# A change to a kernel

A Trainium2 kernel in raw Bass. Each change is traced through the code before it is run; then its result is given, and at the end why.

## The inputs

From the reference program:

~~~python
D_MODEL = 1024
BATCH = 1
SEQ = 128
DEPTH = 1
DEC_BATCH = 1
DEC_SEQ = 256
PAST_LEN = 128
GRID_W = 64
D_CONV = D_MODEL
D_RNN = D_MODEL
N_RNN_HEADS = 8
RNN_HEAD_DIM = D_RNN // N_RNN_HEADS
CONV_MIX_W = 3
CONV_MIX_LEFT = 1
RNN_CONV_W = 4
RNN_CONV_LEFT = 2
RG_C = 8.0
N_GROUPS = 4
EXPERTS_PER_GROUP = 8
N_EXPERTS = N_GROUPS * EXPERTS_PER_GROUP
TOP_K = 2
D_EXPERT = 512
EPS = 1e-6
D_IN = 3 * D_CONV + 2 * D_RNN + 2 * D_MODEL
IN_SPLITS = (D_CONV, 2 * D_CONV, 3 * D_CONV, 3 * D_CONV + D_RNN, 3 * D_CONV + 2 * D_RNN,
             3 * D_CONV + 2 * D_RNN + D_MODEL)
F32 = jnp.float32
kernel_name = 'hybrid_conv_rglru_hmoe_diffusion_step'
~~~

The reference program's inputs, by name, type and shape:

~~~text
x_prompt: float32 [1, 128, 1024]
x_sample: float32 [1, 256, 1024]
state_rnn: float32 [1, 1, 2, 1024]
c: float32 [1, 1024]
c_ctx: float32 [1024]
w_ada: float32 [1, 1024, 6144]
b_ada: float32 [1, 6144]
g_norm1: float32 [1, 1024]
g_norm2: float32 [1, 1024]
w_in: float32 [1, 1024, 7168]
conv_w: float32 [1, 3, 1024]
w_conv_out: float32 [1, 1024, 1024]
rnn_conv_w: float32 [1, 4, 1024]
rnn_conv_b: float32 [1, 1024]
w_gate_a: float32 [1, 2, 8, 128, 128]
b_gate_a: float32 [1, 2, 1024]
w_gate_x: float32 [1, 2, 8, 128, 128]
b_gate_x: float32 [1, 2, 1024]
lam: float32 [1, 2, 1024]
w_rnn_out: float32 [1, 1024, 1024]
w_o: float32 [1, 1024, 1024]
w_router_group: float32 [1, 1024, 4]
b_router_group: float32 [1, 4]
w_router_expert: float32 [1, 1024, 32]
b_router_expert: float32 [1, 32]
w1: float32 [1, 32, 1024, 512]
w3: float32 [1, 32, 1024, 512]
w2: float32 [1, 32, 512, 1024]
g_final: float32 [1024]
~~~

## The kernel

This version passes the check below. Parts that the changes do not touch are left out, as marked.

~~~python
from contextlib import ExitStack
import concourse.bass as bass
from concourse import mybir
F32 = mybir.dt.float32
F32R = mybir.dt.float32r
U32 = mybir.dt.uint32
I32 = mybir.dt.int32
ALU = mybir.AluOpType
ACT = mybir.ActivationFunctionType
AX_X = mybir.AxisListType.X
P = 128
EPS = 1e-6
RG_C = 8.0
GRID_W = 64
def layer_program(nc, x_prompt, x_sample, state_rnn, c, c_ctx, w_ada, b_ada, g_norm1, g_norm2, w_in,
# ... lines 16 to 18 left out
    D = w_o.shape[1]
    NP_TOK = x_prompt.shape[1]
    NS_TOK = x_sample.shape[1]
    T = NP_TOK + NS_TOK
    TT = T // P
    KD = D // P
    NG = w_router_group.shape[2]
    NE = w_router_expert.shape[2]
    EG = NE // NG
    FE = w1.shape[3]
    JF = FE // P
    assert NP_TOK == P and D == 1024 and FE == 512 and NS_TOK % GRID_W == 0
    CW = 512
    CT = CW // P
    SLOTS = 4
    MSLOTS = 6
    SUBS = 3
    QUART = KD * CW // 4
    BANKS = 6
    GAP = 3
    S0 = NP_TOK + GAP
    TG = S0 + NS_TOK
    ROWS = NS_TOK // GRID_W
    CG = 1 + NP_TOK + 1 + ROWS * (GRID_W + 1)
    CAP = 80
    OB = 4
    OC = (T - CAP) // OB
    OT = OB * OC
    assert CAP + OT == T
# ... lines 48 to 54 stand in the diff
    ada_v = w_ada[0].rearrange("(k p) n -> p k n", p=P)
    win_v = w_in[0].rearrange("(k p) n -> p k n", p=P)
    wco_v = w_conv_out[0].rearrange("(k p) n -> p k n", p=P)
    wro_v = w_rnn_out[0].rearrange("(k p) n -> p k n", p=P)
# ... lines 59 to 63 left out
    stream, chunks = [], []
    def add_chunk(kind, half):
        chunks.append((kind, half))
        for m in range(CT):
            stream.append((kind, CT * half + m))
    def add_gates(b):
        for h in (2 * b, 2 * b + 1):
            for d in range(2):
                for x in range(2):
                    stream.append(("gate", h, d, x))
    W_IN = [("xr", 0), 0, ("xr", 1), 1, ("c", 0), ("v", 0), 2, ("g", 0), ("c", 1), 3, ("b", 0), ("v", 1),
# ... lines 75 to 92 stand in the diff
        stream += [("wo", t, 0), ("wo", t, 1)]
        if t >= 1:
            stream += [("h2T", t - 1, 0), ("h2T", t - 1, 1), ("route", t - 1)]
    stream += [("h2T", TT - 1, 0), ("h2T", TT - 1, 1), ("route", TT - 1)]
    stream += [("rank", t) for t in range(TT)] + [("count",), ("list",)]
    N_OF = {s: n for n, s in enumerate(stream)}
    C_OF = {s: n for n, s in enumerate(chunks)}
# ... lines 100 to 102 left out
    with ExitStack() as ctx:
        def sb(name, shape, dt=F32):
            return ctx.enter_context(nc.sbuf_tensor(name, shape, dt))
        def sem(name):
            return ctx.enter_context(nc.semaphore(name))
# ... lines 108 to 122 left out
        h_hl = over("h_hl", "ra", [P, 2, KD, T], F32R)
# ... lines 124 to 127 left out
        hs_hl = over("hs_hl", "gw", [P, 2, KD, T], F32R)
        assert MHL + CHUNK <= sizes["ra"] and 8 * KD * T <= sizes["gw"] + sizes["cp"]
        xcy = over("xcy", "xcy", [P, KD * TG])
# ... lines 131 to 133 left out
        subs = over("subs", "sub", [P, SUBS, 2, QUART], F32R)
        oh = sb("oh", [P, 2 * TT * 2 * NE + TT * NE + TT * 2 * CAP])
        pT = sb("pT", [P, NPAR])
        ident = sb("ident", [P, P])
        ones = sb("ones", [P, P])
        before = sb("before", [P, P])
# ... lines 140 to 149 stand in the diff
        stat = sb("stat", [P, 3, 3, TT])
        wr = sb("wr", [P, KD, NG + NE])
        br = sb("br", [P, NG + NE])
        lg = sb("lg", [P, TT, 8])
        rt = sb("rt", [P, TT, 64])
        rti = sb("rti", [P, TT, 16], U32)
        rank = sb("rank", [P, TT, 2])
        wts = sb("wts", [P, TT, 2])
        slot_f = sb("slot_f", [P, TT, 2])
        slot_u = sb("slot_u", [P, TT, 2], U32)
        main_w = sb("main_w", [P, TT, 2])
        lists = sb("lists", [CAP, NE], U32)
        idx = [sb(f"idx{s}", [CAP, 1], U32) for s in range(2)]
        cmax = sb("cmax", [P, 1])
# ... lines 164 to 169 stand in the diff
        pick = oh[:, 0:n_oh].rearrange("p (t k e) -> p t k e", t=TT, k=2)
        tok_oh = oh[:, n_oh:2 * n_oh].rearrange("p (t k e) -> p t k e", t=TT, k=2)
        both = oh[:, 2 * n_oh:2 * n_oh + TT * NE].rearrange("p (t e) -> p t e", t=TT)
# ... lines 173 to 176 left out
        G1, A2, B2 = mod_sb[:, 0], mod_sb[:, 1], mod_sb[:, 2]
        x_rows = hg[:, :].rearrange("p (t d) -> p t d", t=TT)
        xc = xcy[:, :].rearrange("p (k t) -> p k t", k=KD)
        ya_in = xcy[:, 0:KD * T].rearrange("p (k t) -> p k t", k=KD)
# ... lines 181 to 187 left out
        SA = lru[:, 0:KD * T].rearrange("p (k t) -> p k t", k=KD)
        SB = lru[:, KD * T:2 * KD * T].rearrange("p (k t) -> p k t", k=KD)
        cpad = cp[:, 0:4 * CG].rearrange("p (m t) -> p m t", m=4)
        ycv = cp[:, 4 * CG:].rearrange("p (m t) -> p m t", m=4)
        G2 = cp[:, 0:2 * D].rearrange("p (c d) -> p c d", c=2)
        gfin = cp[:, 2 * D:3 * D]
        gtmp = xrp[:, :, 0:T]
# ... lines 195 to 201 stand in the diff
        h2 = xcy[:, 0:2 * D].rearrange("p (b d) -> p b d", b=2)
        h2T = xcy[:, 2 * D:3 * D].rearrange("p (k t) -> p k t", k=KD)
        row_junk = lru[:, KD * T:KD * T + D]
        xg = xcy[:, 0:2 * D].rearrange("p (b d) -> p b d", b=2)
        y_sb = lru[:, 0:2 * D].rearrange("p (b d) -> p b d", b=2)
        xgT = lru[:, 2 * D:2 * D + 2 * KD * CAP].rearrange("p (b k t) -> p b k t", b=2, k=KD)
# ... lines 208 to 219 left out
        o_rows = ring[:, 1, 0:2 * D].rearrange("p (b d) -> p b d", b=2)
        o_junk = ring[:, 1, 2 * D:3 * D]
        landed = [sem(f"chunk_landed{s}") for s in range(MSLOTS)]
        hi_ready = sem("hi_ready")
# ... lines 224 to 229 stand in the diff
        x_in = sem("x_in")
        x_again = sem("x_rows_again")
        gate_w_in = sem("gate_w_in")
        router_in = sem("router_in")
        consts = sem("consts")
# ... lines 235 to 240 left out
        xs_ready = sem("xs_ready")
# ... lines 242 to 244 left out
        ya_split = sem("ya_split")
        hs_split = sem("hs_split")
# ... lines 247 to 252 left out
        root_done = sem("gate_roots")
        batch_done = sem("scans_done")
        c_ready = sem("c_ready")
# ... lines 256 to 265 stand in the diff
        h2_out = [sem(f"h2_out{t}") for t in range(TT)]
        tops_ready = sem("tops_ready")
        texp_ready = sem("top_exps_ready")
# ... lines 269 to 317 left out
        def wait_tile(eng, name):
            eng.wait_ge(tile_done, N_OF[name] + 1)
        def wait_read(eng, name):
            n = N_OF[name]
            eng.wait_ge(bank_free[n % BANKS], n // BANKS + 1)
        def quarter_of(kind, tile_):
# ... lines 324 to 334 stand in the diff
            if q in VQ:
                eng.wait_ge(lo_v, VQ.index(q) + 1)
            else:
                eng.wait_ge(lo_p, PQ.index(q) + 1)
        def write_lo(eng, q, done):
            src, pair = quarter(q)
            eng.wait_ge(hi_ready, q + 1)
            eng.tensor_tensor(pair[:, 1], src, pair[:, 0].bitcast(F32), ALU.subtract).then_inc(done, 1)
        def wait_chunk(eng, n):
            eng.wait_ge(landed[n % SLOTS], 16 * (n // SLOTS + 1))
        def wait_chunk_used(eng, n):
            if n < NSPLIT:
                wait_split(eng, 4 * n + 3)
            else:
                wait_tile(eng, ("wo", TT - 1, chunks[n][1]))
# ... lines 350 to 357 left out
        def slot_k(n):
            return ring[:, n % SLOTS, :].rearrange("p (k n) -> p k n", k=KD)
# ... lines 360 to 365 left out
        def _(eng):
            for n, (kind, half) in enumerate(chunks):
                if n >= SLOTS:
                    wait_chunk_used(eng, n - SLOTS)
                eng.dma_start(slot_k(n), chunk_src(kind, half)).then_inc(landed[n % SLOTS], 16)
            def load_pair(i, first):
                for s in range(2):
                    for m, (src, used) in enumerate(((w1_v, up_done), (w3_v, gate_done), (w2_v, down_done))):
# ... lines 374 to 376 left out
                        elif q == 2:
                            wait_tile(eng, ("yb", KD - 1))
# ... lines 379 to 382 left out
                        dst = moe_slots[q]
                        if m == 2:
                            dst = dst.rearrange("p (j n) -> p j n", j=JF)
# ... lines 386 to 467 left out
        def _(eng):
            def open_tile(name):
                n = N_OF[name]
                if n >= BANKS:
                    eng.wait_ge(bank_free[n % BANKS], n // BANKS)
                return bank[n % BANKS]
            def transpose_params(j, rows):
                ps = open_tile(("par", j))
                eng.wait_ge(params_in[j], 16 * (7 if j == 0 else 6))
                eng.transpose(ps[:, 0:rows], par_rows[0:rows, j, :], ident[0:rows, 0:rows])\
                    .then_inc(tile_done, 1)
            def transpose_x(k):
                ps = open_tile(("xT", k))
# ... lines 481 to 497 stand in the diff
                    q = quarter_of(kind, CT * half + m)
                    _, pair = quarter(q)
                    wait_split(eng, q)
                    for k in range(KD):
                        if ready is not None and m == 0:
                            eng.wait_ge(ready, k + 1)
                        eng.matmul(ps[:, 0:T], pair[:, 1, k, :], x[:, 0, k, :], start=(k == 0), stop=False)
                        eng.matmul(ps[:, 0:T], pair[:, 0, k, :], x[:, 1, k, :], start=False, stop=False)
                        mm = eng.matmul(ps[:, 0:T], pair[:, 0, k, :], x[:, 0, k, :],
                                        start=False, stop=(k == KD - 1))
                    mm.then_inc(tile_done, 1)
            def gates(b):
                for h in (2 * b, 2 * b + 1):
                    eng.wait_ge(xc_ready, h + 1)
                    for d in range(2):
                        for x in range(2):
                            ps = open_tile(("gate", h, d, x))
                            eng.matmul(ps[:, 0:TG], gw[:, x, d, h, :], xc[:, h, :],
                                       start=True, stop=True).then_inc(tile_done, 1)
            eng.wait_ge(consts, 6)
            transpose_params(0, NPA)
            transpose_params(1, NPAR - NPA)
            eng.wait_ge(xs_ready, TT)
# ... lines 521 to 528 stand in the diff
                        eng.wait_ge(gate_w_in, 64)
# ... lines 530 to 548 stand in the diff
                    n = C_OF[("wo", half)]
                    wait_chunk(eng, n)
                    for k in range(KD):
                        if t == 0 and half == 0:
                            eng.wait_ge(merged_ready, k + 1)
                        mm = eng.matmul(ps[:, :], SA[:, k, t * P:(t + 1) * P], slot_k(n)[:, k, :],
                                        start=(k == 0), stop=(k == KD - 1))
                    mm.then_inc(tile_done, 1)
            def route(t):
                for half in range(2):
# ... lines 559 to 561 left out
                    for m in range(4):
                        k = 4 * half + m
                        mm = eng.transpose(ps[:, m * P:(m + 1) * P], h2[:, t % 2, k * P:(k + 1) * P],
                                           ident[:, :])
                    mm.then_inc(tile_done, 1)
# ... lines 567 to 570 left out
                for k in range(KD):
                    mm = eng.matmul(ps[:, 0:NG + NE], h2T[:, k, :], wr[:, k, :],
                                    start=(k == 0), stop=(k == KD - 1))
                mm.then_inc(tile_done, 1)
# ... lines 575 to 579 left out
            for t in range(TT):
# ... lines 581 to 584 left out
                eng.matmul(ps[:, 0:NE], before[:, :], both[:, t, :], start=(t == 0), stop=True)\
                    .then_inc(tile_done, 1)
            ps = open_tile(("count",))
            for t in range(TT):
                mm = eng.matmul(ps[:, 0:NE], ones[:, :], both[:, t, :], start=(t == 0), stop=(t == TT - 1))
            mm.then_inc(tile_done, 1)
            ps = open_tile(("list",))
            eng.wait_ge(onehots_ready, TT)
            for t in range(TT):
                for k in range(2):
                    mm = eng.matmul(ps[0:CAP, 0:NE], rank_oh[:, t, k, :], tok_oh[:, t, k, :],
# ... lines 596 to 600 left out
            def transpose_rows(e, s, land):
                eng.wait_ge(xg_in[s], land)
                rows = xg[0:CAP, s, :].rearrange("t (p k) -> t k p", k=KD)
                for k in range(KD):
                    b, m = k // 4, k % 4
                    mm = eng.transpose(bank[b][:, m * CAP:(m + 1) * CAP], rows[:, k, :],
                                       ident[0:CAP, 0:CAP])
                mm.then_inc(xg_used, 1)
            def expert(i, s, first, last):
# ... lines 610 to 612 left out
                for m, (b, done) in enumerate(((2, up_done), (3, gate_done))):
# ... lines 614 to 616 left out
                    for j in range(JF):
                        for k in range(KD):
                            mm = eng.matmul(bank[b][:, j * CAP:(j + 1) * CAP],
# ... lines 620 to 631 left out
                for half in range(2):
                    for j in range(JF):
                        mm = eng.matmul(bank[4 + half][0:CAP, :], z[:, s, j * CAP:(j + 1) * CAP],
# ... lines 635 to 647 left out
            with eng.If(most > CAP):
                eng.wait_ge(y_a, NE)
                eng.wait_ge(y_v, NE)
                for b in range(OB):
                    for t in range(TT):
                        for k in range(2):
                            eng.wait_ge(o_onehot, (b * TT + t) * 2 + k + 1)
                            mm = eng.matmul(bank[0][0:OC, b * NE:(b + 1) * NE],
# ... lines 656 to 659 left out
                with eng.Fori(0, NE) as e:
                    eng.wait_ge(o_xg_in, e * (16 * OB) + 16 * OB)
                    for b in range(OB):
                        rows = oxg[0:OC, b, :].rearrange("t (p k) -> t k p", k=KD)
                        eng.wait_ge(o_xgT, e * (2 * OB) + 2 * b + 1)
                        for k in range(KD):
                            mm = eng.transpose(bank[k // 4][:, (k % 4) * OC:(k % 4 + 1) * OC],
                                               rows[:, k, :], ident[0:OC, 0:OC])
                        mm.then_inc(o_trans, 1)
# ... lines 669 to 671 left out
                    for j in range(JF):
                        eng.wait_ge(o_z, e * JF + j + 1)
                        for m in range(2):
                            w = ring[:, m, :].rearrange("p (k n) -> p k n", k=KD)
                            for k in range(KD):
                                mm = eng.matmul(bank[2 + m][:, 0:OT], w[:, k, j * P:(j + 1) * P],
                                                oxgT[:, k, :], start=(k == 0), stop=(k == KD - 1))
                            mm.then_inc(o_prod, 1)
# ... lines 680 to 682 left out
                    for b in range(OB):
                        eng.wait_ge(o_y, e * (2 * OB) + 2 * b + 1)
                        for half in range(2):
                            for j in range(JF):
                                mm = eng.matmul(bank[4 + half][0:OC, :], oz[:, j, b * OC:(b + 1) * OC],
                                                w[:, j, half * 512:(half + 1) * 512],
                                                start=(j == 0), stop=(j == JF - 1))
                        mm.then_inc(o_down, 1)
        @block.scalar
        def _(eng):
            steps = [0]
            def then(ins):
                ins.then_inc(step_a, 1)
                steps[0] += 1
                eng.wait_ge(step_a, steps[0])
            def tile(name):
                n = N_OF[name]
                eng.wait_ge(tile_done, n + 1)
                return bank[n % BANKS], bank_free[n % BANKS]
            fed = [0]
            def feed(last_q):
                while fed[0] <= min(last_q, 4 * NSPLIT - 1):
                    q = fed[0]
                    src, pair = quarter(q)
# ... lines 707 to 715 stand in the diff
                eng.dma_start(dst, src).then_inc(sem_, 16)
            a, b = par_rows[:, 0, :], par_rows[:, 1, :]
            rows_of(a[BADA:48, :], b_ada[0].rearrange("(r p) -> r p", p=P), params_in[0])
# ... lines 719 to 755 left out
            eng.activation(cvec[:, :, :], pT[:, CCTX:CCTX + 2 * KD].rearrange("p (c k) -> p k c", c=2),
                           ACT.Silu).then_inc(cvec_ready, 1)
            eng.wait_ge(cvec_ready, 1)
            eng.activation(cst[:, :, 0:2], cvec[:, :, :], ACT.Copy).then_inc(cvec_ready, 1)
            for k in range(KD):
                ps, free = tile(("xT", k))
# ... lines 762 to 769 stand in the diff
            eng.wait_ge(pads_zero, 2)
            def copy_xr(h):
                ps, free = tile(("xr", h))
                if h >= 2:
                    eng.wait_ge(xc_ready, h - 1)
                eng.activation(xrp[:, h % 2, 2:2 + NP_TOK], ps[:, 0:NP_TOK], ACT.Copy)
# ... lines 776 to 778 left out
            def gate_sigmoids(b):
                if b >= 1:
                    eng.wait_ge(batch_done, b)
                for h in (2 * b, 2 * b + 1):
                    for d in range(2):
                        for x, (dst, bias) in enumerate(((r_b, BGA), (i_b, BGX))):
                            ps, free = tile(("gate", h, d, x))
                            col = bias + d * KD + h
                            eng.activation(dst[:, d, h % 2, :], ps[:, 0:TG], ACT.Sigmoid,
                                           bias=pT[:, col:col + 1]).then_inc(free, 1)
            def gate_exps(b):
                for h in (2 * b, 2 * b + 1):
                    for d in range(2):
                        for x in range(2):
                            n = N_OF[("gate", h, d, x)]
                            eng.wait_ge(bank_free[n % BANKS], n // BANKS + 1)
                if b == 0:
                    eng.wait_ge(rate_ready, 1)
                for h in (2 * b, 2 * b + 1):
                    for d in range(2):
                        col = d * KD + h
                        eng.activation(a_b[:, d, h % 2, :], r_b[:, d, h % 2, :], ACT.Exp,
                                       scale=rate[:, 0, col:col + 1]).then_inc(exp_done, 1)
                for h in (2 * b, 2 * b + 1):
                    for d in range(2):
                        col = d * KD + h
                        eng.activation(r_b[:, d, h % 2, :], r_b[:, d, h % 2, :], ACT.Tanh,
                                       scale=rate[:, 1, col:col + 1]).then_inc(exp_done, 1)
# ... lines 807 to 819 left out
            def gelus(half):
                for m in range(CT):
# ... lines 822 to 827 left out
                    eng.activation(gtmp[:, k % 2, :], ps[:, 0:T], ACT.Gelu_apprx_tanh).then_inc(free, 1)
                    feed_behind("g", k)
            def follow(kind, half):
                for m in range(CT):
                    feed_behind(kind, CT * half + m)
# ... lines 833 to 862 left out
            for kind, dst in (("ma", SA), ("mb", SB)):
                for k in range(KD):
                    ps, free = tile((kind, k))
                    eng.activation(dst[:, k, :], ps[:, 0:T], ACT.Sigmoid).then_inc(free, 1)
                    feed_behind(kind, k)
                    if kind == "mb":
                        eng.wait_ge(hg_ready, KD)
                        eng.activation(hs_hl[:, 0, k, :], hs[:, k, :], ACT.Copy).then_inc(act_hi, 1)
# ... lines 871 to 905 stand in the diff
                    if half == 0 and t >= 1:
                        wait_tile(eng, ("route", t - 1))
                    eng.activation(h2T[:, 4 * half:4 * half + 4, :].rearrange("p k t -> p (k t)"),
                                   ps[:, :], ACT.Copy).then_inc(free, 1)
# ... lines 910 to 930 left out
            def transposed(e, s):
                eng.wait_ge(xg_used, e + 1)
                eng.activation(xgT[:, s, 0:4, :].rearrange("p k t -> p (k t)"), bank[0][:, 0:4 * CAP],
                               ACT.Copy).then_inc(xgT_a, 1)
            def expert_pair(i, first, last):
                for s in range(2):
                    e = i * 2 + s
                    eng.wait_ge(up_done, e + 1)
                    eng.activation(sil, bank[2][:, 0:JF * CAP], ACT.Silu).then_inc(silu_done, 1)
# ... lines 940 to 944 left out
                    eng.activation(y_sb[0:CAP, s, 0:512], bank[4][0:CAP, :], ACT.Copy).then_inc(y_a, 1)
# ... lines 946 to 955 left out
            with eng.If(most > CAP):
                with eng.Fori(0, NE) as e:
# ... lines 958 to 962 left out
                    for j in range(JF):
                        eng.wait_ge(o_prod, e * (2 * JF) + 2 * j + 1)
                        eng.wait_ge(o_z, e * JF + j + 1)
                        eng.activation(osil, bank[2][:, 0:OT], ACT.Silu).then_inc(o_silu, 1)
                    for b in range(OB):
                        eng.wait_ge(o_down, e * OB + b + 1)
                        eng.activation(oy[0:OC, 0:512], bank[4][0:OC, :], ACT.Copy).then_inc(o_y, 1)
# ... lines 970 to 973 left out
            for t in range(TT):
# ... lines 975 to 981 left out
                dst = y_prompt[0] if t == 0 else y_sample[0, (t - 1) * P:t * P, :]
                eng.dma_start(dst, o_rows[:, t % 2, :]).then_inc(out_sent[t], 16)
# ... lines 984 to 987 left out
        def _(eng):
            steps = [0]
            def then(ins):
                ins.then_inc(step_v, 1)
                steps[0] += 1
                eng.wait_ge(step_v, steps[0])
            def tile(name):
                n = N_OF[name]
                eng.wait_ge(tile_done, n + 1)
                return bank[n % BANKS], bank_free[n % BANKS]
            eng.memset(cpad, 0.0).then_inc(pads_zero, 1)
            eng.memset(lg[:, :, :], -3.0e38)
            def mean_square(norm, sl):
                eng.tensor_scalar(stat[:, norm, 1, sl], stat[:, norm, 0, sl], 1.0 / D, EPS,
                                  ALU.mult, ALU.add).then_inc(mean_ready, 1)
# ... lines 1003 to 1006 left out
            for t in range(TT):
                eng.tensor_scalar(xs[:, t, :], x_in_rows[:, t, :], stat[:, 0, 0, t:t + 1], None, ALU.mult)\
                    .then_inc(xs_ready, 1)
            for j, (a, b) in enumerate(((0, NPA), (NPA, NPAR))):
                ps, free = tile(("par", j))
                eng.tensor_copy(pT[:, a:b], ps[:, 0:b - a]).then_inc(free, 1)
# ... lines 1013 to 1018 stand in the diff
            then(eng.tensor_scalar(sp[:, 2, :], sp[:, 1, :], 2.0, None, ALU.add))
            then(eng.reciprocal(sp[:, 3, :], sp[:, 2, :]))
            then(eng.tensor_tensor(sp[:, 2, :], sp[:, 1, :], sp[:, 3, :], ALU.mult))
            then(eng.tensor_tensor(sp[:, 3, :], sp[:, 2, :], sp[:, 2, :], ALU.mult))
            then(eng.tensor_scalar(sp[:, 4, :], sp[:, 3, :], 1.0 / 17, None, ALU.mult))
            for odd in (15, 13, 11, 9, 7, 5, 3):
                then(eng.scalar_tensor_tensor(out=sp[:, 4, :], in0=sp[:, 4, :], scalar=1.0 / odd,
                                              in1=sp[:, 3, :], op0=ALU.add, op1=ALU.mult))
            then(eng.scalar_tensor_tensor(out=sp[:, 4, :], in0=sp[:, 4, :], scalar=1.0,
                                          in1=sp[:, 2, :], op0=ALU.add, op1=ALU.mult))
            then(eng.tensor_scalar(sp[:, 5, :], pT[:, LAM:NPAR], -1.0, 0.0, ALU.mult, ALU.max))
            then(eng.scalar_tensor_tensor(out=sp[:, 5, :], in0=sp[:, 4, :], scalar=2.0,
# ... lines 1031 to 1048 stand in the diff
            then(last)
            for k in range(KD):
                wait_read(eng, ("xT", k))
                for cnd, (a, b) in enumerate(((0, NP_TOK), (NP_TOK, T))):
                    last = eng.tensor_scalar(xTr[:, k, a:b], xTr[:, k, a:b], A1[:, k, cnd:cnd + 1],
                                             mod[:, k, cnd:cnd + 1], ALU.mult, ALU.add)
                last.then_inc(h_whole, 1)
            def split_lo(x_hl, x, k, count, done):
                eng.wait_ge(act_hi, count)
                eng.tensor_tensor(x_hl[:, 1, k, :], x[:, k, :], x_hl[:, 0, k, :].bitcast(F32), ALU.subtract)\
                    .then_inc(done, 1)
# ... lines 1060 to 1062 left out
            def conv_rnn(h):
# ... lines 1064 to 1067 left out
                for tap in range(1, 4):
                    col = RCW + tap * KD + h
# ... lines 1070 to 1075 left out
            def gate_inputs(b):
                for h in (2 * b, 2 * b + 1):
                    for d in range(2):
                        n = N_OF[("gate", h, d, 1)]
                        eng.wait_ge(bank_free[n % BANKS], n // BANKS + 1)
# ... lines 1081 to 1087 left out
            def scans(b):
# ... lines 1089 to 1093 left out
                for hh in range(2):
# ... lines 1095 to 1097 left out
                    last = eng.tensor_tensor_scan(r_b[:, 1, hh, ::-1], a_b[:, 1, hh, ::-1],
# ... lines 1099 to 1106 left out
            def conv_grid(half):
                for m in range(CT):
# ... lines 1109 to 1120 left out
                    dst = ycv[:, m, 0:CG - 2]
                    then(eng.tensor_scalar(dst, src[:, 0:CG - 2], pT[:, CVW + k:CVW + k + 1], None, ALU.mult))
                    for tap in range(1, 3):
                        col = CVW + tap * KD + k
# ... lines 1125 to 1143 left out
            def times_gelu(half):
                for m in range(CT):
                    k = CT * half + m
                    n = N_OF[("g", k)]
                    eng.wait_ge(bank_free[n % BANKS], n // BANKS + 1)
# ... lines 1149 to 1166 left out
            times_b(0)
            conv_grid(1)
            times_b(1)
            times_gelu(1)
# ... lines 1171 to 1204 stand in the diff
                    cols = slice(half * CW, (half + 1) * CW)
                    ps, free = tile(("wo", t, half))
                    eng.tensor_tensor(wo_tmp, ps[:, :], G1[:, cnd, cols], ALU.mult).then_inc(free, 1)
                    eng.wait_ge(free, N_OF[("wo", t, half)] // BANKS + 1)
                    ins = eng.tensor_tensor(x_rows[:, t, cols], x_rows[:, t, cols], wo_tmp, ALU.add)
# ... lines 1210 to 1214 left out
            def norm2(t):
                cnd = 0 if t == 0 else 1
                eng.wait_ge(rms_ready, t + 2)
                then(eng.reciprocal(stat[:, 1, 0, t:t + 1], stat[:, 1, 2, t:t + 1]))
                if t >= 2:
                    eng.wait_ge(h2_out[t - 2], 16)
                    eng.wait_ge(tile_done, N_OF[("h2T", t - 2, 1)] + 1)
# ... lines 1222 to 1226 left out
            def choose(t):
# ... lines 1228 to 1231 left out
                eng.tensor_tensor(le[:, t, :], ps[:, NG:NG + NE], br[:, NG:], ALU.add).then_inc(free, 1)
# ... lines 1233 to 1250 left out
                for k in range(2):
                    last = eng.tensor_scalar(pick[:, t, k, :], iota[:, 0:NE], r[:, 46 + k:47 + k], None,
# ... lines 1253 to 1261 left out
                for k in range(2):
                    last = eng.tensor_scalar(tok_oh[:, t, k, :], pick[:, t, k, :], tok[:, t:t + 1], None,
                                             ALU.mult)
            def place(t):
# ... lines 1266 to 1271 left out
                for k in range(2):
                    last = eng.tensor_scalar(rank_oh[:, t, k, :], iota[:, 0:CAP], rank[:, t, k:k + 1],
                                             None, ALU.is_equal)
                last.then_inc(onehots_ready, 1)
                eng.scalar_tensor_tensor(out=main_w[:, t, :], in0=rank[:, t, :], scalar=float(CAP),
                                         in1=wts[:, t, :], op0=ALU.is_lt, op1=ALU.mult)
                then(eng.tensor_scalar(slot_f[:, t, :], rank[:, t, :], float(CAP - 1), None, ALU.min))
# ... lines 1279 to 1285 stand in the diff
                residual(t)
                norm2(t)
                if t >= 1:
# ... lines 1289 to 1302 left out
            def expert_pair(i, first, last):
                for s in range(2):
# ... lines 1305 to 1307 left out
                    eng.tensor_tensor(z[:, s, :], bank[3][:, 0:JF * CAP], sil, ALU.mult).then_inc(z_ready, 1)
# ... lines 1309 to 1313 left out
                    eng.tensor_copy(y_sb[0:CAP, s, 512:D], bank[5][0:CAP, :]).then_inc(y_v, 1)
            transposed(0, 0)
            expert_pair(0, True, False)
# ... lines 1317 to 1323 stand in the diff
                then(eng.scalar_tensor_tensor(out=y0, in0=y1, scalar=w[:, t, 1:2], in1=y0,
                                              op0=ALU.mult, op1=ALU.add))
                then(eng.tensor_tensor(y0, y0, G2[:, 0 if t == 0 else 1, :], ALU.mult))
                eng.tensor_tensor(x_rows[:, t, :], x_rows[:, t, :], y0, ALU.add).then_inc(done, 1)
            eng.wait_ge(flag_ready, 1)
            most = eng.value_load(flag[0:1, 0:1], min_val=0, max_val=T)
            with eng.If(most > CAP):
# ... lines 1331 to 1348 left out
                with eng.Fori(0, NE) as e:
# ... lines 1350 to 1354 left out
                    for j in range(JF):
                        eng.wait_ge(o_silu, e * JF + j + 1)
                        eng.wait_ge(o_prod, e * (2 * JF) + 2 * j + 2)
                        eng.tensor_tensor(oz[:, j, :], bank[3][:, 0:OT], osil, ALU.mult).then_inc(o_z, 1)
                    for b in range(OB):
                        eng.wait_ge(o_y, e * (2 * OB) + 2 * b + 2)
                        eng.tensor_copy(oy[0:OC, 512:D], bank[5][0:OC, :]).then_inc(o_y, 1)
# ... lines 1362 to 1395 left out
def kernel(**inputs):
# ... lines 1397 to 1402 left out
    for name in _INS:
        a = _np.ascontiguousarray(inputs[name])
        arrays[f"in_{name}"] = a
        args.append(nc.dram_tensor(f"in_{name}", a.shape, _mybir.dt.from_np(a.dtype), kind="ExternalInput").ap())
    d = inputs["c"].shape[1]
    outs = [inputs["x_prompt"].shape, inputs["x_sample"].shape, (inputs["x_prompt"].shape[0], 1, 2, d)]
    for i, shape in enumerate(outs):
        args.append(nc.dram_tensor(f"out_{i}", shape, _mybir.dt.float32, kind="ExternalOutput").ap())
# ... lines 1411 to 1413 left out
~~~

## The check

Each version is built for the chip and then run in the instruction-level simulator with its race detector on. The run must end, and the outputs must be finite and agree with the reference within bounds. A version can fail by a data race, a semaphore race, a deadlock, NaN or inf, wrong values, a read of memory that it has not written, or a refusal by the build. The simulator fills memory that was never written with NaN and refuses most reads of bytes that still belong to an earlier tile.

## Change 1, to the kernel above

~~~diff
--- before.py
+++ after.py
@@ -48,7 +48,6 @@
     BADA, CCTX, CSMP, GN1, GN2, STF, STB = 0, 48, 56, 64, 72, 80, 88
     CVW, RCW, RCB, BGA, BGX, LAM, NPAR = 96, 120, 152, 160, 176, 192, 208
     NPA = 96
-    rowvec = nc.dram_tensor("mod_rows", [8, D], F32).ap()
     h2_dram = nc.dram_tensor("h2_rows", [T, D], F32).ap()
     y_dram = nc.dram_tensor("expert_rows", [NE * CAP, D], F32).ap()
     oy_dram = nc.dram_tensor("overflow_rows", [NE * OT, D], F32).ap()
@@ -75,18 +74,25 @@
             ("b", 1), ("g", 1), ("ma", 0), ("ma", 1), ("mb", 0), ("mb", 1)]
     stream += [("par", 0), ("par", 1)] + [("xT", k) for k in range(KD)]
     for j in range(4):
-        add_chunk("ada", j)
+        chunks.append(("ada", j))
+        stream.append(("adaR", j))
+        if j:
+            stream.append(("adaC", j - 1))
+    stream.append(("adaC", 3))
     for item in W_IN:
         if isinstance(item, int):
             add_gates(item)
         else:
             add_chunk(*item)
+    for kind in ("yb", "ya"):
+        add_chunk(kind, 0)
+        add_chunk(kind, 1)
     for j in range(4, 12):
-        add_chunk("ada", j)
-    add_chunk("ya", 0)
-    stream += [("rows",), ("state",)]
-    for kind, half in (("ya", 1), ("yb", 0), ("yb", 1)):
-        add_chunk(kind, half)
+        chunks.append(("ada", j))
+        stream.append(("adaR", j))
+        if j > 4:
+            stream += [("adaB", j - 1, 0), ("adaB", j - 1, 1)]
+    stream += [("adaB", 11, 0), ("adaB", 11, 1), ("state",)]
     NSPLIT = len(chunks)
     chunks += [("wo", 0), ("wo", 1)]
     for t in range(TT):
@@ -140,10 +146,12 @@
         iota = sb("iota", [P, T])
         tok = sb("tok", [P, TT])
         cvec = sb("cvec", [P, KD, 2])
-        cst = sb("cst", [P, KD, 4], F32R)
-        mod = sb("mod", [P, 6 * KD, 2])
+        cst_all = sb("cst", [P, 4 * KD + P], F32R)
+        selc = sb("selc", [5, 2])
+        selv = sb("selv", [5, 2])
+        selb = sb("selb", [5, 2, P])
+        mod = sb("mod", [P, 2 * KD, 2])
         A1 = sb("A1", [P, KD, 2])
-        rowsrc = sb("rowsrc", [P, 8, KD])
         sp = sb("sp", [P, 6, 16])
         rate = sb("rate", [P, 2, 16])
         stc = sb("stc", [P, 16])
@@ -164,6 +172,7 @@
         flag = sb("flag", [P, 1], I32)
         oidx = [sb(f"oidx{b}", [OC, 1], U32) for b in range(OB)]
         bank = [ctx.enter_context(nc.psum_tensor(f"bank{i}", [P, 512], F32)) for i in range(BANKS)]
+        cst = cst_all[:, 0:4 * KD].rearrange("p (k n) -> p k n", k=KD)
         x_in_rows = xcy[:, 0:TT * D].rearrange("p (t d) -> p t d", t=TT)
         oh_u = oh[:, :].bitcast(U32)
         n_oh = TT * 2 * NE
@@ -195,7 +204,8 @@
         xrp_f = xrp[:, :, :].rearrange("p b t -> p (b t)")
         wo_tmp = xrp_f[:, 0:CW]
         par_rows = xrp_f[:, 0:2 * P].rearrange("p (j n) -> p j n", j=2)
-        rows_sb = xrp_f[0:64, CW:CW + P]
+        ABUF = 4
+        arow = xcy[0:5, 0:ABUF * CW].rearrange("p (s n) -> p s n", s=ABUF)
         st_sb = xrp_f[0:16, CW + P:CW + 2 * P]
         le = xrp_f[:, CW:CW + TT * NE].rearrange("p (t e) -> p t e", t=TT)
         rank_m = xrp_f[:, 0:2 * NE].rearrange("p (k e) -> p k e", k=2)
@@ -224,6 +234,7 @@
         lo_v = sem("lo_by_vector")
         lo_p = sem("lo_by_gpsimd")
         act_hi = sem("activation_hi")
+        ada_quarter = sem("ada_quarter_used")
         tile_done = sem("tile_done")
         bank_free = [sem(f"bank_free{s}") for s in range(BANKS)]
         params_in = [sem("params_a_in"), sem("params_b_in")]
@@ -256,10 +267,11 @@
         conv_done = sem("conv_done")
         hg_ready = sem("hg_ready")
         merged_ready = sem("merged_ready")
-        rowsrc_ready = sem("rowsrc_ready")
-        rows_out = sem("rows_out")
-        bcast_in = sem("bcast_in")
-        g2_in = sem("g2_in")
+        selectors = sem("selectors")
+        arow_ready = sem("ada_rows_ready")
+        arow_bias_in = [sem(f"ada_bias_in{s}") for s in range(ABUF)]
+        gn2_in = sem("g_norm2_in")
+        gfin_in = sem("g_final_in")
         state_out = sem("state_out")
         x1_ready = sem("x1_ready")
         h2_ready = sem("h2_ready")
@@ -324,11 +336,34 @@
             return 4 * C_OF[(kind, tile_ // CT)] + tile_ % CT
         def quarter(q):
             n, m = q // CT, q % CT
-            pair = subs[:, q % SUBS, :, :].rearrange("p x (k n) -> p x k n", k=KD)
-            return slot_k(n)[:, :, m * P:(m + 1) * P], pair
-        def tile_of(q):
+            pair = subs[:, q % SUBS, :, :]
+            if chunks[n][0] == "ada":
+                return slot_k(n)[:, 2 * m:2 * m + 2, :], pair.rearrange("p x (k n) -> p x k n", k=2)
+            return slot_k(n)[:, :, m * P:(m + 1) * P], pair.rearrange("p x (k n) -> p x k n", k=KD)
+        def wait_quarter_used(eng, q):
             kind, half = chunks[q // CT]
-            return (kind, CT * half + q % CT)
+            if kind != "ada":
+                wait_tile(eng, (kind, CT * half + q % CT))
+            elif q % CT == CT - 1:
+                wait_tile(eng, ("adaR", half))
+            else:
+                eng.wait_ge(ada_quarter, (CT - 1) * half + q % CT + 1)
+        def ada_rows_of(eng, j, share):
+            v, cols = j // 2 - 2, slice(j % 2 * CW, (j % 2 + 1) * CW)
+            dst = (G1, B2, A2, G2)[v]
+            scaled = v == 2
+            for cnd in range(2):
+                if share == (1 if scaled else cnd):
+                    ps, free = bank[N_OF[("adaB", j, cnd)] % BANKS], bank_free[N_OF[("adaB", j, cnd)] % BANKS]
+                    wait_tile(eng, ("adaB", j, cnd))
+                    out = dst[:, cnd, cols]
+                    if scaled:
+                        eng.scalar_tensor_tensor(out=out, in0=ps[:, :], scalar=1.0, in1=out,
+                                                 op0=ALU.add, op1=ALU.mult).then_inc(free, 1)
+                    elif share == 0:
+                        eng.activation(out, ps[:, :], ACT.Copy).then_inc(free, 1)
+                    else:
+                        eng.tensor_copy(out, ps[:, :]).then_inc(free, 1)
         VQ = [q for q in range(4 * NSPLIT) if chunks[q // CT][0] == "ada"]
         PQ = [q for q in range(4 * NSPLIT) if chunks[q // CT][0] != "ada"]
         def wait_split(eng, q):
@@ -481,17 +516,33 @@
                 for t in range(TT):
                     mm = eng.transpose(ps[:, t * P:(t + 1) * P], xs[:, t, k * P:(k + 1) * P], ident[:, :])
                 mm.then_inc(tile_done, 1)
-            def ada(j):
+            def ada_rows(j):
+                ps = open_tile(("adaR", j))
                 for m in range(CT):
-                    ps = open_tile(("ada", CT * j + m))
-                    q = quarter_of("ada", CT * j + m)
+                    q = 4 * C_OF[("ada", j)] + m
                     _, pair = quarter(q)
                     wait_split(eng, q)
-                    for k in range(KD):
-                        eng.matmul(ps[:, 0:4], pair[:, 1, k, :], cst[:, k, :], start=(k == 0), stop=False)
-                        mm = eng.matmul(ps[:, 0:4], pair[:, 0, k, :], cst[:, k, :],
-                                        start=False, stop=(k == KD - 1))
-                    mm.then_inc(tile_done, 1)
+                    for kk in range(2):
+                        k = 2 * m + kk
+                        c4 = cst_all[:, 4 * k:4 * k + P]
+                        eng.matmul(ps[:, :], c4, pair[:, 1, kk, :], start=(k == 0), stop=False)
+                        mm = eng.matmul(ps[:, :], c4, pair[:, 0, kk, :], start=False, stop=(k == KD - 1))
+                    mm.then_inc(tile_done if m == CT - 1 else ada_quarter, 1)
+            def ada_columns(j):
+                ps = open_tile(("adaC", j))
+                eng.wait_ge(arow_ready, j + 1)
+                for m in range(CT):
+                    mm = eng.matmul(ps[:, 2 * m:2 * m + 2], arow[0:4, j % ABUF, m * P:(m + 1) * P],
+                                    selc[0:4, :], start=True, stop=True)
+                mm.then_inc(tile_done, 1)
+            def ada_spread(j):
+                for cnd in range(2):
+                    ps = open_tile(("adaB", j, cnd))
+                    if cnd == 0:
+                        eng.wait_ge(arow_ready, j + 1)
+                        eng.wait_ge(arow_bias_in[j % ABUF], 16 * (j // ABUF))
+                    eng.matmul(ps[:, :], selb[:, cnd, :], arow[:, j % ABUF, :], start=True, stop=True)\
+                        .then_inc(tile_done, 1)
             def project(kind, half, x, ready=None):
                 for m in range(CT):
                     ps = open_tile((kind, CT * half + m))
@@ -521,8 +572,12 @@
             for k in range(KD):
                 transpose_x(k)
             eng.wait_ge(cvec_ready, 3)
+            eng.wait_ge(selectors, 4)
             for j in range(4):
-                ada(j)
+                ada_rows(j)
+                if j:
+                    ada_columns(j - 1)
+            ada_columns(3)
             for n, item in enumerate(W_IN):
                 if isinstance(item, int):
                     if item == 0:
@@ -530,19 +585,18 @@
                     gates(item)
                 else:
                     project(item[0], item[1], h_hl, h_ready if n == 0 else None)
+            project("yb", 0, hs_hl, hs_split)
+            project("yb", 1, hs_hl)
+            project("ya", 0, h_hl, ya_split)
+            project("ya", 1, h_hl)
             for j in range(4, 12):
-                ada(j)
-            project("ya", 0, h_hl, ya_split)
-            ps = open_tile(("rows",))
-            eng.wait_ge(rowsrc_ready, 1)
-            eng.transpose(ps[0:64, 0:P], rowsrc[:, :, :].rearrange("p v k -> p (v k)"), ident[:, :])\
-                .then_inc(tile_done, 1)
+                ada_rows(j)
+                if j > 4:
+                    ada_spread(j - 1)
+            ada_spread(11)
             ps = open_tile(("state",))
             eng.wait_ge(batch_done, 4)
             eng.transpose(ps[0:16, 0:P], stc[:, :], ident[:, :]).then_inc(tile_done, 1)
-            project("ya", 1, h_hl)
-            project("yb", 0, hs_hl, hs_split)
-            project("yb", 1, hs_hl)
             def out_rows(t):
                 for half in range(2):
                     ps = open_tile(("wo", t, half))
@@ -707,9 +761,22 @@
                     if q % 4 == 0:
                         wait_chunk(eng, q // 4)
                     if q >= SUBS:
-                        wait_tile(eng, tile_of(q - SUBS))
+                        wait_quarter_used(eng, q - SUBS)
                     eng.activation(pair[:, 0], src, ACT.Copy).then_inc(hi_ready, 1)
                     fed[0] += 1
+            def ada_copies(j):
+                for m in range(CT):
+                    feed(4 * C_OF[("ada", j)] + m + SUBS)
+                ps, free = tile(("adaR", j))
+                if j < 4:
+                    eng.wait_ge(xs_ready, TT)
+                else:
+                    if j >= 2 * ABUF:
+                        wait_tile(eng, ("adaB", j - ABUF, 1))
+                    eng.dma_start(arow[4:5, j % ABUF, :], b_ada[0:1, j * CW:(j + 1) * CW])\
+                        .then_inc(arow_bias_in[j % ABUF], 16)
+                eng.activation(arow[0:4, j % ABUF, :], ps[0:4, :], ACT.Copy)\
+                    .then_inc(arow_ready, 1)
             def feed_behind(kind, k):
                 feed(quarter_of(kind, k) + SUBS)
             def rows_of(dst, src, sem_):
@@ -762,8 +829,8 @@
                 eng.activation(xTr[:, k, :], ps[:, 0:T], ACT.Copy).then_inc(free, 1)
                 if k == 3:
                     feed(2)
-            for p in range(4 * CT):
-                feed_behind("ada", p)
+            for j in range(4):
+                ada_copies(j)
             for k in range(KD):
                 eng.wait_ge(h_whole, k + 1)
                 eng.activation(h_hl[:, 0, k, :], xTr[:, k, :], ACT.Copy).then_inc(act_hi, 1)
@@ -871,35 +938,27 @@
             eng.wait_ge(hs_split, KD)
             rows_of(x_rows[:, 0, :], x_prompt[0], x_again)
             rows_of(x_rows[:, 1:TT, :], x_sample[0].rearrange("(t p) d -> p t d", p=P), x_again)
-            for p in range(4 * CT, 12 * CT):
-                feed_behind("ada", p)
-                k = (p - 4 * CT) // 2
-                if p % 2 == 1 and k < KD:
-                    wait_read(eng, ("b", k))
-                    wait_tile(eng, ("mb", KD - 1))
-                    eng.activation(h_hl[:, 0, k, :], ya_in[:, k, :], ACT.Copy).then_inc(act_hi, 1)
+            for k in range(KD):
+                feed_behind("yb", k)
+                if k == 2:
+                    for kk in range(KD):
+                        wait_read(eng, ("b", kk))
+                        eng.activation(h_hl[:, 0, kk, :], ya_in[:, kk, :], ACT.Copy).then_inc(act_hi, 1)
             follow("ya", 0)
-            ps, free = tile(("rows",))
-            eng.activation(rows_sb, ps[0:64, 0:P], ACT.Copy).then_inc(free, 1)
-            wait_read(eng, ("rows",))
-            eng.dma_start(rowvec.rearrange("v (k p) -> (v k) p", p=P), rows_sb).then_inc(rows_out, 16)
+            follow("ya", 1)
+            for cnd in range(2):
+                eng.dma_start(A2[:, cnd, :], g_norm2[0].partition_broadcast(P)).then_inc(gn2_in, 16)
+            eng.dma_start(gfin, g_final.partition_broadcast(P)).then_inc(gfin_in, 16)
+            for j in range(4, 12):
+                ada_copies(j)
+                if j > 4:
+                    ada_rows_of(eng, j - 1, 0)
+            ada_rows_of(eng, 11, 0)
             ps, free = tile(("state",))
             eng.activation(st_sb, ps[0:16, 0:P], ACT.Copy).then_inc(free, 1)
             wait_read(eng, ("state",))
             eng.dma_start(state_new[0, 0].rearrange("d (k p) -> (d k) p", p=P), st_sb)\
                 .then_inc(state_out, 16)
-            def spread(v, dst, sem_):
-                for cnd in range(2):
-                    eng.dma_start(dst[:, cnd, :], rowvec[2 * v + cnd].partition_broadcast(P)).then_inc(sem_, 16)
-            follow("ya", 1)
-            eng.wait_ge(rows_out, 16)
-            for v, dst in enumerate((G1, A2, B2)):
-                spread(v, dst, bcast_in)
-            follow("yb", 0)
-            follow("yb", 1)
-            wait_tile(eng, ("yb", KD - 1))
-            spread(3, G2, g2_in)
-            eng.dma_start(gfin, g_final.partition_broadcast(P)).then_inc(g2_in, 16)
             def route_copies(t):
                 for half in range(2):
                     ps, free = tile(("h2T", t, half))
@@ -1013,6 +1072,8 @@
                 wait_read(eng, ("par", j))
             eng.memset(xrp[:, :, :], 0.0).then_inc(pads_zero, 1)
             eng.wait_ge(cvec_ready, 2)
+            eng.wait_ge(consts, 2)
+            eng.tensor_scalar(cst_all[:, 4 * KD:], ones[:, :], 0.0, None, ALU.mult)
             eng.tensor_tensor(cst[:, :, 2:4], cvec[:, :, :], cst[:, :, 0:2].bitcast(F32), ALU.subtract)\
                 .then_inc(cvec_ready, 1)
             eng.wait_ge(lam_exp, 1)
@@ -1031,18 +1092,32 @@
                                           in1=sp[:, 5, :], op0=ALU.mult, op1=ALU.add))
             eng.tensor_scalar(rate[:, 0, :], sp[:, 5, :], -RG_C, None, ALU.mult)
             eng.tensor_scalar(rate[:, 1, :], sp[:, 5, :], RG_C, None, ALU.mult).then_inc(rate_ready, 1)
-            def ada(p):
-                ps, free = tile(("ada", p))
-                then(eng.tensor_scalar(mod[:, p, :], ps[:, 0:2], pT[:, BADA + p:BADA + p + 1], None, ALU.add))
-                eng.tensor_tensor(mod[:, p, :], ps[:, 2:4], mod[:, p, :], ALU.add).then_inc(free, 1)
-                q = quarter_of("ada", p) + SUBS
-                if q in VQ:
-                    write_lo(eng, q, lo_v)
-            for p in range(SUBS):
-                write_lo(eng, quarter_of("ada", p), lo_v)
-            for p in range(4 * CT):
-                ada(p)
-            wait_read(eng, ("ada", 4 * CT - 1))
+            eng.wait_ge(consts, 6)
+            eng.tensor_tensor(selc[:, :], ident[0:5, 0:2], ident[0:5, 2:4], ALU.add).then_inc(selectors, 1)
+            eng.wait_ge(selectors, 1)
+            eng.tensor_scalar(selv[:, :], selc[:, :], ident[0:5, 4:5], None, ALU.add).then_inc(selectors, 1)
+            eng.wait_ge(selectors, 2)
+            for cnd in range(2):
+                eng.tensor_scalar(selb[:, cnd, :], ones[0:5, :], selv[:, cnd:cnd + 1], None, ALU.mult)\
+                    .then_inc(selectors, 1)
+            def ada_lo(j, ms):
+                for m in ms:
+                    write_lo(eng, 4 * C_OF[("ada", j)] + m, lo_v)
+            def ada_columns(j):
+                ps, free = tile(("adaC", j))
+                bias = pT[:, BADA + CT * j:BADA + CT * (j + 1)]
+                for cnd in range(2):
+                    last = eng.tensor_tensor(
+                        mod[:, CT * j:CT * (j + 1), cnd],
+                        ps[:, 0:2 * CT].rearrange("p (m c) -> p m c", c=2)[:, :, cnd], bias, ALU.add)
+                last.then_inc(free, 1)
+            for j in range(4):
+                ada_lo(j, range(CT))
+                if j:
+                    ada_columns(j - 1)
+            ada_columns(3)
+            for j in range(4):
+                wait_read(eng, ("adaC", j))
             for cnd in range(2):
                 last = eng.scalar_tensor_tensor(out=A1[:, :, cnd], in0=mod[:, KD:2 * KD, cnd], scalar=1.0,
                                                 in1=pT[:, GN1:GN1 + KD], op0=ALU.add, op1=ALU.mult)
@@ -1171,34 +1246,26 @@
             for k in range(KD):
                 eng.wait_ge(hg_ready, k + 1)
                 split_lo(hs_hl, hs, k, KD + k + 1, hs_split)
-            for p in range(4 * CT, 4 * CT + SUBS):
-                write_lo(eng, quarter_of("ada", p), lo_v)
-            for p in range(4 * CT, 12 * CT):
-                ada(p)
-                k = (p - 4 * CT) // 2
-                if p % 2 == 1 and k < KD:
-                    split_lo(h_hl, ya_in, k, 2 * KD + k + 1, ya_split)
-            wait_read(eng, ("ada", 12 * CT - 1))
-            for cnd in range(2):
-                for v, col in ((0, 2), (2, 3), (3, 5)):
-                    eng.tensor_copy(rowsrc[:, 2 * v + cnd, :], mod[:, col * KD:(col + 1) * KD, cnd])
-                last = eng.scalar_tensor_tensor(out=rowsrc[:, 2 + cnd, :], in0=mod[:, 4 * KD:5 * KD, cnd],
-                                                scalar=1.0, in1=pT[:, GN2:GN2 + KD],
-                                                op0=ALU.add, op1=ALU.mult)
-            last.then_inc(rowsrc_ready, 1)
+            for k in range(KD):
+                ps, free = tile(("yb", k))
+                wait_read(eng, ("mb", k))
+                eng.tensor_tensor(SB[:, k, :], ps[:, 0:T], SB[:, k, :], ALU.mult).then_inc(free, 1)
+                if k == 2:
+                    for kk in range(KD):
+                        split_lo(h_hl, ya_in, kk, 2 * KD + kk + 1, ya_split)
             for k in range(KD):
                 ps, free = tile(("ya", k))
-                n = N_OF[("ma", k)]
-                eng.wait_ge(bank_free[n % BANKS], n // BANKS + 1)
+                wait_read(eng, ("ma", k))
                 eng.tensor_tensor(SA[:, k, :], ps[:, 0:T], SA[:, k, :], ALU.mult).then_inc(free, 1)
-            for k in range(KD):
-                ps, free = tile(("yb", k))
-                n = N_OF[("mb", k)]
-                eng.wait_ge(bank_free[n % BANKS], n // BANKS + 1)
-                eng.tensor_tensor(SB[:, k, :], ps[:, 0:T], SB[:, k, :], ALU.mult).then_inc(free, 1)
-                n = N_OF[("yb", k)]
-                eng.wait_ge(free, n // BANKS + 1)
+                wait_read(eng, ("ya", k))
+                wait_read(eng, ("yb", k))
                 eng.tensor_tensor(SA[:, k, :], SA[:, k, :], SB[:, k, :], ALU.add).then_inc(merged_ready, 1)
+            eng.wait_ge(gn2_in, 32)
+            for j in range(4, 12):
+                ada_lo(j, range(CT))
+                if j > 4:
+                    ada_rows_of(eng, j - 1, 1)
+            ada_rows_of(eng, 11, 1)
             def residual(t):
                 cnd = 0 if t == 0 else 1
                 for half in range(2):
@@ -1279,7 +1346,9 @@
                 then(eng.scalar_tensor_tensor(out=slot_f[:, t, :], in0=rt[:, t, 46:48], scalar=float(CAP),
                                               in1=slot_f[:, t, :], op0=ALU.mult, op1=ALU.add))
                 eng.tensor_copy(slot_u[:, t, :], slot_f[:, t, :]).then_inc(slots_ready, 1)
-            eng.wait_ge(bcast_in, 16 * 6)
+            for j in range(4, 12):
+                for cnd in range(2):
+                    wait_read(eng, ("adaB", j, cnd))
             eng.wait_ge(x_again, 32)
             eng.wait_ge(consts, 6)
             for t in range(TT):
@@ -1317,7 +1386,7 @@
             with eng.Fori(1, PAIRS - 1) as i:
                 expert_pair(i, False, False)
             expert_pair(PAIRS - 1, False, True)
-            eng.wait_ge(g2_in, 16 * 3)
+            eng.wait_ge(gfin_in, 16)
             def add_experts(t, w, done, then):
                 y0, y1 = yg[:, t % 2, 0, :], yg[:, t % 2, 1, :]
                 then(eng.tensor_scalar(y0, y0, w[:, t, 0:1], None, ALU.mult))
~~~

### Trace

1. Hunks in order.
- `mod_rows` DRAM buffer dropped.
- `stream` and `chunks` reordered: each ada chunk now makes an `adaR` tile, plus `adaC` (j 0-3) or two `adaB` (j 4-11). This renumbers `N_OF`, hence banks and `bank_free` counts. `yb` goes before `ya`.
- `cst_all` [128,160] F32R, `selc`, `selv` and `selb` on 5 partitions; `mod` shrinks, `rowsrc` goes.
- `cst` becomes a view of `cst_all`. `arow` is `xcy[0:5, 0:2048]`, four slots.
- Semaphores: `ada_quarter`, `selectors`, `arow_ready`, `arow_bias_in[4]`, `gn2_in`, `gfin_in` in; the row-bounce ones out.
- `quarter` gets an ada layout; `wait_quarter_used` and `ada_rows_of` are added.
- Tensor engine: `ada_rows`, `ada_columns`, `ada_spread`; new call order.
- Scalar engine: `ada_copies`, new order, direct broadcasts of `g_norm2` and `g_final`.
- Vector engine: zero fill of `cst_all`, selectors, `ada_lo`, `ada_columns`, merges with `yb` first, waits on `adaB`.

2. Stationary operand of `ada_rows`. `c4 = cst_all[:, 4 * k:4 * k + P]`: k=0 takes 0..127, k=7 takes 28..155, inside 160. Columns 0..31 come from the two `cst` writers, 32..159 from `eng.tensor_scalar(cst_all[:, 4 * KD:], ones[:, :], 0.0, ...)`. The tensor engine passes `eng.wait_ge(cvec_ready, 3)`, whose third increment sits on the vector instruction after the fill in a strict FIFO. Rows 0..3 of the result are the wanted products; higher rows are finite and unread. Whether `ones` is complete at `consts` 2 rests on left-out lines.

3. Selectors. `selc = ident[0:5,0:2] + ident[0:5,2:4]` gives column 0 ones in rows 0 and 2, column 1 ones in rows 1 and 3. That adds the hi and lo halves of each condition. `selv` adds `ident[0:5,4:5]`, a one in row 4 for the bias. Increments are 1+1+2 = 4, matching `eng.wait_ge(selectors, 4)`. Each dependent vector read has a wait. Closed.

4. Split ring. `ada_quarter` gets three increments per j (m = 0, 1, 2), and m = 3 raises `tile_done`. The wait for q is `(CT - 1) * half + q % CT + 1`: j=0, m=0 gives 1; j=1, m=0 gives 4; j=11, m=2 gives 36. All agree. In the first trips the scalar engine feeds q up to 6 for j=0, and q=6 needs q=3 used, which is `adaR` 0. Vector `ada_lo(0)` and `ada_lo(1)` supply q 0..7, enough for tiles `adaR` 0 and 1. No cycle here.

5. Is `arow` written over live data? For j < 4 it overlays `x_in_rows`, with `eng.wait_ge(xs_ready, TT)` closing the vector reads. For j ≥ 4 it overlays `ya_in`. The scalar engine waits for tile `adaR` 4, which the tensor engine produces after `project("ya", 0, h_hl, ya_split)` has waited for all eight splits. Slot reuse at j ≥ 8 waits for `adaB` (j-4, 1). The bias wait is 16 for j 4..7 and 32 for 8..11, as issued. Closed.

6. Bank accounting. `open_tile` says `eng.wait_ge(bank_free[n % BANKS], n // BANKS)` for n ≥ 6, so every tile must add one to its bank's semaphore once read. The numbering from the new `stream` is:
- par 0,1: n = 0,1
- xT 0..7: n = 2..9
- adaR0 = 10 (bank 4), adaR1 = 11 (bank 5)
- adaC0 = 12 (bank 0), adaR2 = 13 (bank 1)
- adaC1 = 14 (bank 2), adaR3 = 15 (bank 3)
- adaC2 = 16 (bank 4), adaC3 = 17 (bank 5)

7. Who frees each kind? `par` ends in `.then_inc(free, 1)` on vector, and `xT` does so on scalar. `adaC` has `last.then_inc(free, 1)`. `adaB` has `.then_inc(free, 1)` on every branch of `ada_rows_of`. For `adaR`, the sole reader is `ada_copies`: `ps, free = tile(("adaR", j))`, then `eng.activation(arow[0:4, j % ABUF, :], ps[0:4, :], ACT.Copy)` with `.then_inc(arow_ready, 1)`. The name `free` is fetched and never used. Could another engine raise it? On the tensor engine, `ada_rows` raises only `ada_quarter` and `tile_done`. On vector, `ada_lo` raises only `lo_v`. No printed line frees an `adaR` tile, and this tile kind exists only in the new lines.

8. Counts by hand as the tensor engine opens tiles:
- n=10: `bank_free[4]` ≥ 1, from n=4. Passes.
- n=11: `bank_free[5]` ≥ 1, from n=5. Passes.
- n=12: `bank_free[0]` ≥ 2, from n=0 and n=6. Passes.
- n=13: `bank_free[1]` ≥ 2, from n=1 and n=7. Passes.
- n=14: `bank_free[2]` ≥ 2, from n=2 and n=8. Passes.
- n=15: `bank_free[3]` ≥ 2, from n=3 and n=9. Passes.
- n=16 (`adaC` 2): `bank_free[4]` ≥ 2. Only n=4 has raised it; n=10 was `adaR` 0, so the value is 1.

The next increment of `bank_free[4]` would come from vector `ada_columns(2)`, which reads tile 16 itself. The tensor engine waits on an event that needs its own later work.

9. Does everything else stop too? Vector passes `ada_columns(1)` and waits in `ada_columns(2)` on `tile_done` 17, which stays at 16. The scalar engine finishes `ada_copies(3)`, then waits for `h_whole`, which vector raises only after the columns. The remaining engines depend on these. The stall holds on every schedule.

10. Remaining places, briefly. The merge adds after both products by `wait_read` on `ya` and `yb`. `A2` is loaded with `g_norm2` on both conditions and vector waits for `gn2_in` 32 before scaling. `gfin` is waited for at 16. The `rowvec` writes, reads and waits are removed together. None of these is reached before the stall.

11. Weighing. The one certain fault is the missing release of `adaR` tiles, met at tile 16, early in the run. The `consts` 2 threshold is only an open point in unseen lines. The new operands before the stall are plain fp32 or F32R operands in legal memories. Forecast: the tensor engine hangs in `open_tile(("adaC", 2))` with `bank_free[4]` at 1 instead of 2, and the run ends as a deadlock.

Verdict before the run: it deadlocks (chance of passing: 3 in 100).

### Result

The version deadlocked.

~~~text
DeadlockException: Deadlock detected!
simulate(): machine quiescent with 29 timeline(s) still parked — deadlock:
  core 0 I-218: parked on SemWait { wait: SyncWait { sync_type: semaphore, id: 106, ant_name: Some("hi_ready"), wait_mode: sem_ge_imm, wait_value: Some(20), wait_reg: None }, receive_overhead_ns: 35 }
  core 0 I-3940: parked on SemWait { wait: SyncWait { sync_type: semaphore, id: 134, ant_name: Some("h_before_split"), wait_mode: sem_ge_imm, wait_value: Some(1), wait_reg: None }, receive_overhead_ns: 8 }
[cut]
~~~

## Trying a fix

Steps 7 to 9 found it: no `adaR` tile releases its bank. The parked `hi_ready` 20 matches feeding stopped after q=18 in `ada_copies(3)`; `h_before_split` 1 is likely step 9's `h_whole` wait. The message is cut. The copy must raise `free`, which can also announce `arow`.

~~~diff
--- before.py
+++ after.py
@@ -269,5 +269,4 @@
         merged_ready = sem("merged_ready")
         selectors = sem("selectors")
-        arow_ready = sem("ada_rows_ready")
         arow_bias_in = [sem(f"ada_bias_in{s}") for s in range(ABUF)]
         gn2_in = sem("g_norm2_in")
@@ -531,5 +530,5 @@
             def ada_columns(j):
                 ps = open_tile(("adaC", j))
-                eng.wait_ge(arow_ready, j + 1)
+                wait_read(eng, ("adaR", j))
                 for m in range(CT):
                     mm = eng.matmul(ps[:, 2 * m:2 * m + 2], arow[0:4, j % ABUF, m * P:(m + 1) * P],
@@ -540,5 +539,5 @@
                     ps = open_tile(("adaB", j, cnd))
                     if cnd == 0:
-                        eng.wait_ge(arow_ready, j + 1)
+                        wait_read(eng, ("adaR", j))
                         eng.wait_ge(arow_bias_in[j % ABUF], 16 * (j // ABUF))
                     eng.matmul(ps[:, :], selb[:, cnd, :], arow[:, j % ABUF, :], start=True, stop=True)\
@@ -777,5 +776,5 @@
                         .then_inc(arow_bias_in[j % ABUF], 16)
                 eng.activation(arow[0:4, j % ABUF, :], ps[0:4, :], ACT.Copy)\
-                    .then_inc(arow_ready, 1)
+                    .then_inc(free, 1)
             def feed_behind(kind, k):
                 feed(quarter_of(kind, k) + SUBS)
~~~

Each `adaR` copy now raises its bank once, so `bank_free[4]` reaches 2 for tile 16, and later tiles count evenly. `wait_read` waits for that same copy, so rows 0..3 of `arow` are complete before `adaC` and `adaB` read them; a later increment of that bank is ordered behind the release. The risk is what the deadlock hid: the `yb` before `ya` order, and left-out expert-weight loads whose waits were written for the old order. Chance of passing: 80 in 100.

The patched version passed the check.

The run passes, so the stall is gone and nothing that it hid fails this check. The patch cures the fault: each `adaR` copy now raises its bank's semaphore. It gives up no overlap and no part of the change, since both `wait_read` lines wait for the same copy that raised `arow_ready`. The risk that the try named about expert-weight loads was in part a guess at left-out lines; one of their waits, `wait_tile(eng, ("yb", KD - 1))`, is printed. The patched version was not run on a chip.

## Why change 1 failed

`open_tile` sets the rule: a bank opens for tile n once `bank_free[n % BANKS]` reaches `n // BANKS`, so the reader of each tile has to raise its bank's semaphore once. Before the change, vector's `ada(p)` did so with `.then_inc(free, 1)` on its last read. The change moved that read to the scalar engine and left the release behind. A chip would hang too (not run): the Trainium skill's page on debugging hangs lists unsatisfiable semaphore waits as a cause.

The trace in hindsight. The forecast was right. Step 8 decided it, on step 7's finding that `free` is fetched for `adaR` and never raised; both hold.

Step 2's readiness of `ones` at `consts` 2 rested on left-out lines. Step 9's "The remaining engines depend on these" was in part a guess at such lines; the parked `hi_ready` wait supports it. The patched version keeps the `consts` 2 wait, the selectors, the `arow` overlays and the bias counts unchanged, so the simulator accepted them; that says nothing about the chip. The trace named no second fault, and the run of the patched version showed none.

To carry over. When a change adds a tile kind to a ring whose reuse waits count releases by tile number, check that each tile of the new kind has its bank's release semaphore raised once, after its last read, and run the count to the first reuse of the new tile's bank.
